# A change to a kernel

A Trainium2 kernel in raw Bass. Each change is traced through the code before it is run; then its result is given, and at the end why.

## The inputs

From the reference program:

~~~python
D_MODEL = 1024
BATCH = 1
SEQ = 256
DEPTH = 2
DEC_BATCH = 8
DEC_SEQ = 1
PAST_LEN = 2048
PAGE_SIZE = 128
N_EVEN = (DEPTH + 1) // 2
N_ODD = DEPTH // 2
MIX_WIDTH = D_MODEL
HG_HEADS = 4
HG_DK = 128
HG_DV = MIX_WIDTH // 2 // HG_HEADS
GLA_HEADS = 4
GLA_DV = MIX_WIDTH // 2 // GLA_HEADS
GLA_DK = GLA_DV // 2
GLA_RANK = 16
GLA_GATE_NORM = 16.0
ML_HEADS = 4
ML_DV = MIX_WIDTH // ML_HEADS
ML_DK = ML_DV // 2
CONV_W = 4
ML_QK = 2 * ML_HEADS * ML_DK
D_FF_DENSE = 2816
D_FF_EXPERT = 3584
N_EXPERTS = 8
TOP_K = 2
CHUNK = 64
EPS = 1e-5
ALPHA = (2.0 * DEPTH) ** 0.25
BETA = (8.0 * DEPTH) ** -0.25
EVEN_WIDTHS = (HG_HEADS * HG_DK, HG_HEADS * HG_DK, HG_HEADS * HG_DV, HG_HEADS * HG_DV,
               GLA_HEADS * GLA_DK, GLA_HEADS * GLA_DK, GLA_HEADS * GLA_DV, GLA_HEADS * GLA_DV,
               GLA_RANK)
EVEN_IN = (2 * HG_HEADS * HG_DK + 2 * HG_HEADS * HG_DV + 2 * GLA_HEADS * GLA_DK
           + 2 * GLA_HEADS * GLA_DV + GLA_RANK)
F32 = jnp.float32
~~~

The reference program's inputs, by name, type and shape:

~~~text
x_prompt: float32 [1, 256, 1024]
x_sample: float32 [8, 1, 1024]
state_hgrn: float32 [1, 8, 4, 128, 128]
state_gla: float32 [1, 8, 4, 64, 128]
state_mlstm_C: float32 [1, 8, 4, 128, 256]
state_mlstm_n: float32 [1, 8, 4, 128]
state_mlstm_m: float32 [1, 8, 4]
state_mlstm_conv: float32 [1, 8, 3, 1024]
w_in_even: float32 [1, 1024, 3600]
hg_lower_bounds: float32 [2, 512]
w_gk: float32 [1, 16, 256]
b_gk: float32 [1, 256]
gn_hg: float32 [1, 128]
gn_gla: float32 [1, 128]
w_out_even: float32 [1, 1024, 1024]
w1_dense: float32 [1, 1024, 2816]
w3_dense: float32 [1, 1024, 2816]
w2_dense: float32 [1, 2816, 1024]
w_in_odd: float32 [1, 1024, 3080]
b_gate_odd: float32 [1, 8]
conv_w: float32 [1, 4, 1024]
conv_b: float32 [1, 1024]
hn_w: float32 [1, 1024]
w_out_odd: float32 [1, 1024, 1024]
w_router: float32 [1, 1024, 8]
w1_moe: float32 [1, 8, 1024, 3584]
w3_moe: float32 [1, 8, 1024, 3584]
w2_moe: float32 [1, 8, 3584, 1024]
ln1_g: float32 [2, 1024]
ln1_b: float32 [2, 1024]
ln2_g: float32 [2, 1024]
ln2_b: float32 [2, 1024]
~~~

## The kernel

This version passes the check below. Parts that the changes do not touch are left out, as marked.

~~~python
import concourse.bass as bass
from concourse import mybir
from contextlib import ExitStack
import numpy as np
F32 = mybir.dt.float32
F32R = mybir.dt.float32r
I32 = mybir.dt.int32
U32 = mybir.dt.uint32
ALU = mybir.AluOpType
ACT = mybir.ActivationFunctionType
AX = mybir.AxisListType
P = 128
D = 1024
KD = D // P
NP_ = 256
NS = 8
N = NP_ + NS
DEPTH = 2
ALPHA = (2.0 * DEPTH) ** 0.25
# ... lines 20 to 34 left out
NE = 8
FE = 3584 // P
CAP = P
MAXPASS = -(-N // CAP)
TT = [(0, P), (P, P), (2 * P, NS)]
RING = 4
BLK = 512
NBLK = FE * P // BLK
GPJ = 3 * FE
NSPLIT = 4
W13_AT, W2_AT, ORDER = [], [], []
for _b in range(NBLK + 1):
    if _b < NBLK:
        W13_AT.append(len(ORDER))
        ORDER += [(_w, _b, _k) for _k in range(KD // 2) for _w in ("w1", "w3")]
    if _b > 0:
        W2_AT.append(len(ORDER))
        ORDER += [("w2", _b - 1, _f) for _f in range(BLK // P)]
# ... lines 53 to 61 stand in the diff
PAIRS = len(SAMPLES_BEHIND) - 1
LN_VECS = ["ln1g0", "ln1b0", "ln2g0", "ln2b0", "ln1g1", "ln1b1", "ln2g1", "ln2b1"]
LN_OF = [("ln1g0", "ln1b0"), ("ln2g0", "ln2b0"), ("ln1g1", "ln1b1"), ("ln2g1", "ln2b1")]
VEC, _at = {}, 0
# ... lines 66 to 71 left out
for _n, _w in [("ident", P), ("ones", P), ("causal64", CH), ("neg", P), ("before", P), ("iota", P), ("valid", 1),
               ("eps", 1), ("one", 1)]:
    CON[_n] = (_at, _at + _w)
    _at += _w
NCON = _at
def bc(ap, shape):
    return ap.to_broadcast(list(shape))
# ... lines 79 to 86 stand in the diff
        con = sb("con", [P, NCON])
        whi, wlo = sb("whi", [P, NSPLIT, D], F32R), sb("wlo", [P, NSPLIT, D], F32R)
        high, low = sb("high", [P, KD * N], F32R), sb("low", [P, KD * N], F32R)
        Xh, Xl = (t[:, :].rearrange("p (k n) -> p k n", k=KD) for t in (high, low))
        xgh, xgl = (t[:, 0:KD * CAP].rearrange("p (k n) -> p k n", k=KD) for t in (high, low))
        hTh, hTl = (t[:, KD * CAP:KD * CAP + 2 * BLK].rearrange("p (b f n) -> p b f n", b=2, f=4) for t in (high, low))
        unit = sb("unit", [NS, NS], F32R)
        vec = sb("vec", [P, NVEC])
        wgr = sb("wgr", [P, KD, RANK])
        wgate = sb("wgate", [P, KD, 2 * MH])
        wrout = sb("wrout", [P, KD, NE])
        wgk = sb("wgk", [RANK, GPAIR * P])
        bgate = sb("bgate", [MH, 2])
        m0 = sb("m0", [MH, NS])
        X = sb("X", [P, KD, N])
# ... lines 102 to 108 stand in the diff
        vsh, vsl = high[0:NS, 0:D], low[0:NS, 0:D]
        spare = lbt[:, 0, 0:1]
        def con_(n):
            a, b = CON[n]
            return con[:, a:b]
# ... lines 114 to 116 left out
        ident, ones = con_("ident"), con_("ones")
        eps, one = con_("eps"), con_("one")
        cur = [0]
        def region(cols, rows=P):
            a = cur[0]
            cur[0] += cols
            assert cur[0] <= ARENA, cur[0]
            return arena[0:rows, a:a + cols]
# ... lines 125 to 135 left out
        S = region(KT * P).rearrange("p (j n) -> p j n", j=KT)
# ... lines 137 to 144 left out
        o0 = R
# ... lines 146 to 149 left out
        cur[0] = 0
        hT = region(FD * N).rearrange("p (f n) -> p f n", f=FD)
        sil = region(2 * N).rearrange("p (a n) -> p a n", a=2)
        cur[0] = 0
# ... lines 154 to 157 left out
        vtokf = region(2 * D)
# ... lines 159 to 173 left out
        rows = region(5 * N, MH).rearrange("p (i n) -> p i n", i=5)
# ... lines 175 to 179 left out
        kvb = [SQ[:, 0:4, 0:MDV], SQ[:, 4:8, 0:MDV]]
        Cs = state[:, 0:8192].rearrange("p (h b n) -> p h b n", h=MH, b=NS)
        h1 = R
        cur[0] = 0
# ... lines 184 to 193 stand in the diff
        sel = region(3 * NE).rearrange("p (t e) -> p t e", t=3)
        gat = region(3 * NE).rearrange("p (t e) -> p t e", t=3)
        rnk = region(3 * NE).rearrange("p (t e) -> p t e", t=3)
        ixf = region(3 * 8).rearrange("p (t e) -> p t e", t=3)
        w12 = region(3 * 3).rearrange("p (i t) -> p i t", i=3)
        NJ = MAXPASS * NE
# ... lines 200 to 207 stand in the diff
        high_ready, low_ready = sem("high_ready"), sem("low_ready")
        xh_ready, xl_ready = sem("xh_ready"), sem("xl_ready")
        x_loaded, small_loaded, scan_mask_loaded = sem("x_loaded"), sem("small_loaded"), sem("scan_mask_loaded")
        state0_loaded, state1_loaded, conv_loaded = sem("state0_loaded"), sem("state1_loaded"), sem("conv_loaded")
# ... lines 212 to 234 left out
        kw_ready, h1_ready, vtok1_ready = sem("kw_ready"), sem("h1_ready"), sem("vtok1_ready")
        vsh1_ready, vs1_ready = sem("vsh1_ready"), sem("vs1_ready")
        fwb_ready, qn_ready, kv_ready, cnew_ready = sem("fwb_ready"), sem("qn_ready"), sem("kv_ready"), sem("cnew_ready")
# ... lines 238 to 254 stand in the diff
        for i in range(0, 28, 3):
            loads.append(("w_in0", i, min(3, 28 - i)))
        for i in range(0, 8, 3):
# ... lines 258 to 265 left out
        LS = {(n, i): s for s, (n, i, _) in enumerate(loads)}
# ... lines 267 to 288 left out
        jobs += ["fw", ("bc", 0), ("bc", 1)]
        for h in range(MH + 1):
# ... lines 291 to 300 left out
            if h + 2 < MH:
                jobs += [("bc", h + 2)]
        jobs += [("hm", h) for h in range(MH)] + [("hv", h) for h in range(MH)]
        jobs += [("mix", 2, j) for j in range(KD)] + [("mean", 2), ("var", 2)]
        jobs += [("lg", t) for t in range(3)] + [("xt", t, a) for t in range(3) for a in range(2)] + ["rank", "count"]
        J = {n: i for i, n in enumerate(jobs)}
        NJOB = len(jobs)
        assert len(J) == NJOB
# ... lines 309 to 311 left out
        tiles += [(LS[("w13", f)], i, (n, f)) for f in range(FD) for i, n in enumerate(("h1", "h3"))]
# ... lines 313 to 340 left out
        class Own:
            def __init__(self, eng, s):
                self.eng, self.s, self.n = eng, s, 0
            def settle(self, ins):
                ins.then_inc(self.s, 1)
                self.n += 1
                self.eng.wait_ge(self.s, self.n)
            def start(self, ins):
                ins.then_inc(self.s, 1)
                self.n += 1
# ... lines 351 to 354 left out
        def _(sp):
            sp.dma_start(X[:], A["x"]).then_inc(x_loaded, 16)
# ... lines 357 to 366 left out
            def expert(job, row0, first=False):
                for f in range(FE):
                    if first and f < RING:
                        wait_slot_used(sp, NL + f - RING)
                    else:
                        sp.wait_ge(wlo_ready, job * GPJ + 3 * (f - RING + 1))
# ... lines 373 to 378 left out
            sp.wait_ge(more_ready, 1)
            more = sp.value_load(nmore[0:1, 0:1], min_val=0, max_val=MAXPASS - 1)
# ... lines 381 to 385 left out
        def _(pe):
# ... lines 387 to 394 left out
            def done(ins):
                ins.then_inc(psum_ready, 1)
# ... lines 397 to 420 left out
            pe.wait_ge(small_loaded, 16 * 7)
# ... lines 422 to 486 left out
            def spread(out, b, part):
                pick = bc(unit[:, b:b + 1], [NS, P])
# ... lines 489 to 601 left out
            for h in range(MH):
                q, k = qk[:, h, :], qk[:, MH + h, :]
                out = job(("kt1", h))
                for s in range(2):
                    mm = pe.transpose(out[:, s * P:(s + 1) * P], k[:, s * P:(s + 1) * P], ident)
# ... lines 607 to 637 left out
                if h + 2 < MH:
                    done(pe.matmul(job(("bc", h + 2))[:, 0:NP_], picks[h + 2], bcrow[:, 0:NP_], start=True, stop=True))
# ... lines 640 to 651 left out
            for t, (t0, n) in enumerate(TT):
                done(product(job(("lg", t))[0:n, 0:NE], lambda c: X[:, c, t0:t0 + n], lambda c: wrout[:, c, :], KD))
            for t, (t0, n) in enumerate(TT):
                for a in range(2):
                    out = job(("xt", t, a))
                    for i in range(4):
                        mm = pe.transpose(out[0:n, i * P:(i + 1) * P], X[:, 4 * a + i, t0:t0 + n], ident)
                    done(mm)
            pe.wait_ge(sel_ready, 1)
            out = job("rank")
            for t in range(3):
                for s in range(t + 1):
                    mm = pe.matmul(out[:, t * NE:(t + 1) * NE], con_("before") if s == t else ones, sel[:, s, :],
                                   start=(s == 0), stop=(s == t))
            done(mm)
            done(product(job("count")[:, 0:NE], lambda c: ones, lambda c: sel[:, c, :], 3))
            for b in range(8):
# ... lines 669 to 680 stand in the diff
                pe.wait_ge(wlo_ready, j * GPJ + (g + 1))
                return whi[:, g % NSPLIT, :], wlo[:, g % NSPLIT, :]
            def hidden(j, b):
                g0_ = W13_AT[b]
                if b == 1:
                    pe.wait_ge(sc_added, j * KD + 1)
                for kp in range(KD // 2):
                    for i in range(2):
                        g = g0_ + 2 * kp + i
                        wh, wl = granule(j, g)
                        for kk in range(2):
                            k = 2 * kp + kk
                            c = slice(kk * BLK, (kk + 1) * BLK)
                            mm = split_product(bank[2 * (b % 2) + i], xgh[:, k, :], xgl[:, k, :], wh[:, c], wl[:, c],
                                               k == 0, k == KD - 1)
                        mm.then_inc(granule_used, 1)
                    if kp == 1 and b > 0:
                        turn(j, b - 1)
# ... lines 699 to 710 stand in the diff
                    wh, wl = granule(j, W2_AT[b] + f)
                    c = slice(a * BLK, (a + 1) * BLK)
                    mm = split_product(bank[4 + a], hTh[:, b % 2, f, :], hTl[:, b % 2, f, :], wh[:, c], wl[:, c],
                                       b == 0 and f == 0, last and f == 3)
                    if a == 1:
                        mm.then_inc(granule_used, 1)
                    elif last and f == 3:
                        mm.then_inc(y_psum, 1)
            def expert(j, last=False):
# ... lines 720 to 732 stand in the diff
                pe.wait_ge(gt_ready, j + 1)
                if not last:
# ... lines 735 to 747 stand in the diff
            with pe.Fori(0, more * NE + (NE - 1)) as j:
                expert(j)
            expert(more * NE + (NE - 1), last=True)
            layernorm(3)
        @block.scalar
        def _(act):
            own = Own(act, act_own)
            A_ = nc.scalar.activation
            act.dma_start(con[:], A["con"]).then_inc(small_loaded, 16)
            act.dma_start(vec[:], A["vec"]).then_inc(small_loaded, 16)
            act.dma_start(wgk[:], A["w_gk"]).then_inc(small_loaded, 16)
            act.dma_start(wgate[:], A["w_gate"]).then_inc(small_loaded, 16)
            act.dma_start(wrout[:], A["w_router"]).then_inc(small_loaded, 16)
            act.dma_start(bgate[:], A["b_gate"]).then_inc(small_loaded, 16)
            act.dma_start(m0[:], A["m0"]).then_inc(small_loaded, 16)
            act.dma_start(maskf, A["scan_mask"]).then_inc(scan_mask_loaded, 16)
            act.dma_start(state[:, 0:6144], A["state0"]).then_inc(state0_loaded, 16)
            def round_input(src, k):
                A_(Xh[:, k, :], src[:, k, :], ACT.Copy).then_inc(xh_ready, 1)
            def round_tile(g):
                load, part, _ = tiles[g]
# ... lines 769 to 771 left out
                A_(whi[:, g % NSPLIT, :], ring[:, load % RING, part * D:(part + 1) * D], ACT.Copy).then_inc(high_ready, 1)
            act.wait_ge(x_loaded, 32)
            for k in range(KD):
                round_input(X, k)
            for g in range(NSPLIT):
                round_tile(g)
            act.wait_ge(small_loaded, 16 * 7)
            act.wait_ge(lb_diff_ready, 1)
            A_(lbt[:, 1, :], lbt[:, 0, :], ACT.Sigmoid).then_inc(lb_ready, 1)
            def take(name, out, func, n=N, rows=P, **kw):
                return A_(out, see(act, name)[0:rows, 0:n], func, **kw)
            take("gr", gr_sb, ACT.Copy, rows=RANK).then_inc(freed("gr"), 1)
            act.wait_ge(freed("gr"), 1)
            act.nop().then_inc(gr_ready, 1)
            for h in range(HG):
                round_tile(h + NSPLIT)
                take(("z", h), g0[:, h, :], ACT.Sigmoid).then_inc(sig_ready, 1)
                take(("z", h), k0[:, h, :], ACT.Sigmoid, scale=-1.0).then_inc(freed(("z", h)), 1)
            for h in range(HG):
                round_tile(4 + h + NSPLIT)
                take(("z", 4 + h), q0[:, h, :], ACT.Silu).then_inc(freed(("z", 4 + h)), 1)
            for h in range(HV):
                round_tile(8 + h + NSPLIT)
                take(("z", 8 + h), gate0[:, h, :], ACT.Silu).then_inc(freed(("z", 8 + h)), 1)
# ... lines 796 to 799 left out
            own.settle(A_(glt[:, 1], glt[:, 1], ACT.Exp, scale=-1.0))
            A_(glt[:, 1], glt[:, 1], ACT.Ln, bias=one).then_inc(gla_l_ready, 1)
            for j in range(GPAIR):
                round_tile(16 + j + NSPLIT)
                take(("z", 16 + j), k0[:, HG + j, :], ACT.Copy).then_inc(freed(("z", 16 + j)), 1)
            for j in range(GPAIR):
                round_tile(18 + j + NSPLIT)
                z = see(act, ("z", 18 + j))
                for i in range(2):
                    r = slice(GLA_DK * i, GLA_DK * (i + 1))
# ... lines 810 to 812 left out
            for h in range(HG):
                round_tile(20 + h + NSPLIT)
                take(("z", 20 + h), v0[:, h, :], ACT.Copy).then_inc(freed(("z", 20 + h)), 1)
# ... lines 816 to 825 left out
            for h in range(HG, HV):
                round_tile(20 + h + NSPLIT)
                take(("z", 20 + h), v0[:, h, :], ACT.Copy).then_inc(freed(("z", 20 + h)), 1)
# ... lines 829 to 839 left out
            for m in range(2):
                take(("vst", m), vsh[:, m * 512:(m + 1) * 512], ACT.Copy, n=512, rows=NS).then_inc(vsh_ready, 1)
# ... lines 842 to 855 left out
            for h in range(HV):
                take(("ss", h), SQ[:, h, :], ACT.Ln, scale=1.0 / P, bias=eps).then_inc(freed(("ss", h)), 1)
            for h in range(HV):
                act.wait_ge(freed(("ss", h)), J[("ss", h)] // 8 + 1)
                A_(SQ[:, h, :], SQ[:, h, :], ACT.Exp, scale=-0.5).then_inc(rms_ready, 1)
# ... lines 861 to 865 left out
            def layernorm(n):
                for k in range(KD):
                    if k % 2 == 0:
                        act.wait_ge(centred, KD // 2 * n + k // 2 + 1)
                    A_(SQ[:, k, :], R[:, k, :], ACT.Square).then_inc(sq_ready, 1)
# ... lines 871 to 879 left out
                A_(nm[:], nm[:], ACT.Exp, scale=-0.5).then_inc(rstd_ready, 1)
                for k in range(KD):
                    act.wait_ge(scaled, KD * n + k + 1)
                    A_(X[:, k, :], R[:, k, :], ACT.Identity, bias=vec_(LN_OF[n][1], k)).then_inc(x_ready, 1)
                    if n < 2:
                        A_(Xh[:, k, :], R[:, k, :], ACT.Identity, bias=vec_(LN_OF[n][1], k)).then_inc(xh_ready, 1)
# ... lines 886 to 894 left out
            def round_hidden(f):
                act.wait_ge(h_ready, f + 1)
                wait_h_free(act, f)
                A_(Xh[:, f % KD, :], hT[:, f, :], ACT.Copy).then_inc(hh_ready, 1)
# ... lines 899 to 913 left out
            A_(rows[:, 2, :], rows[:, 2, :], ACT.Ln, bias=one[0:MH]).then_inc(lga_ready, 1)
# ... lines 915 to 917 left out
            for i in range(KD):
# ... lines 919 to 921 left out
                take(("y", i), up[:, i, 3:3 + NP_], ACT.Copy, n=NP_).then_inc(u_ready, 1)
# ... lines 923 to 948 left out
            for m in range(4):
                for s in range(2):
                    own.start(A_(vtok[:, s, 2 * m * P:(2 * m + 2) * P].rearrange("p (j n) -> p j n", j=2),
                                 see(act, ("vt1", m))[:, :].rearrange("p (j s n) -> p j s n", j=2, s=2)[:, :, s, :],
                                 ACT.Copy))
# ... lines 954 to 956 left out
            for m in range(2):
                take(("vs1", m), vsh[:, m * 512:(m + 1) * 512], ACT.Copy, n=512, rows=NS).then_inc(vsh1_ready, 1)
            own.settle(take("acol", acol.rearrange("p s h -> p (s h)"), ACT.Copy, n=2 * MH))
            act.nop().then_inc(freed("acol"), 1)
            def decays(h):
# ... lines 962 to 964 left out
                own.start(A_(Dk[:, h % 2, 0:NP_], arg[:, h % 2, 0:NP_], ACT.Exp, bias=acol[:, 0, h:h + 1]))
                own.start(A_(Dk[:, h % 2, NP_:384], arg[:, h % 2, NP_:384], ACT.Exp, bias=acol[:, 1, h:h + 1]))
                own.wait()
                act.nop().then_inc(decay_ready, 1)
            def outer_products(h):
                for b in SAMPLES_BEHIND[h]:
                    if b >= 2:
                        act.wait_ge(cnew_ready, b - 1)
                    for i in range(2):
                        wb = see(act, ("wb", b, i))
                        for n in range(2):
                            own.start(A_(kvb[b % 2][:, 2 * i + n, :], wb[:, n * MDV:(n + 1) * MDV], ACT.Copy,
# ... lines 977 to 982 left out
            for h in range(MH):
                outer_products(h)
                own.settle(take(("C", h), Cout[:, h, :], ACT.Copy, n=257))
# ... lines 986 to 994 left out
            for h in range(MH):
                take(("hv", h), hsq[:, 2 * h, :], ACT.Ln, scale=1.0 / MDV, bias=eps).then_inc(freed(("hv", h)), 1)
            for h in range(MH):
                act.wait_ge(freed(("hv", h)), J[("hv", h)] // 8 + 1)
                A_(hsq[:, 2 * h, :], hsq[:, 2 * h, :], ACT.Exp, scale=-0.5).then_inc(hstd_ready, 1)
# ... lines 1000 to 1007 left out
            def round_granule(j, g, first=False):
# ... lines 1009 to 1011 left out
                if not first:
                    act.wait_ge(granule_used, j * GPJ + (g + 1))
                A_(whi[:, g % NSPLIT, :], ring[:, s % RING, (g % 3) * D:(g % 3 + 1) * D], ACT.Copy).then_inc(whi_ready, 1)
# ... lines 1015 to 1033 stand in the diff
                    round_granule(j, g)
                    if g in SILU_AT:
                        b = SILU_AT[g]
                        act.wait_ge(granule_used, j * GPJ + (W13_AT[b] + 8 + NSPLIT))
                        A_(sE, bank[2 * (b % 2)], ACT.Silu).then_inc(silE_ready, 1)
# ... lines 1039 to 1060 stand in the diff
            layernorm(3)
        @block.vector
        def _(dve):
            own = Own(dve, dve_own)
            V = nc.vector
            def rest_of_input(src, k, stage):
                dve.wait_ge(xh_ready, KD * stage + k + 1)
                V.tensor_tensor(Xl[:, k, :], src[:, k, :], Xh[:, k, :].bitcast(F32), ALU.subtract).then_inc(xl_ready, 1)
            def rest_of_tiles(first, last):
                for g in range(first, last):
                    load, part, _ = tiles[g]
                    dve.wait_ge(high_ready, g + 1)
                    V.tensor_tensor(wlo[:, g % NSPLIT, :], ring[:, load % RING, part * D:(part + 1) * D],
                                    whi[:, g % NSPLIT, :].bitcast(F32), ALU.subtract).then_inc(low_ready, 1)
            for k in range(KD):
                rest_of_input(X, k, 0)
            rest_of_tiles(0, NSPLIT)
            dve.wait_ge(small_loaded, 16 * 7)
            V.tensor_tensor(lbt[:, 0, :], vec_("lb0", 0, HG), vec_("lb1", 0, HG), ALU.subtract).then_inc(lb_diff_ready, 1)
# ... lines 1080 to 1085 stand in the diff
                dve.wait_ge(freed(("z", h)), J[("z", h)] // 8 + 1)
                own.start(V.tensor_scalar(k0[:, h, :], k0[:, h, :], lbt[:, 2, h:h + 1], None, ALU.mult))
                own.wait()
                dve.nop().then_inc(f_ready, 1)
                rest_of_tiles(NSPLIT + h, NSPLIT + h + 1)
            for j in range(GPAIR):
                own.settle(V.tensor_scalar(glt[:, 0, j, :], see(dve, ("glag", j))[:, 0:N], vec_("bgk", j), None, ALU.add))
# ... lines 1093 to 1097 left out
            own.settle(V.tensor_tensor(glt[:, 2], glt[:, 2], glt[:, 1], ALU.subtract))
            own.settle(V.tensor_scalar(g0[:, HG:KT, :], glt[:, 2], 1.0 / GATE_NORM, None, ALU.mult))
            dve.wait_ge(scan_mask_loaded, 16)
            own.settle(V.tensor_tensor_scan(b0f, maskf, g0f, 0.0, ALU.mult, ALU.add))
            bb = chunks(b0)
            V.tensor_tensor(chunks(g0), bb, bc(bb[:, :, :, CH // 2 - 1:CH // 2], [P, KT, NC, CH]), ALU.subtract)\
                .then_inc(dist_ready, 1)
            V.tensor_tensor(eml[:, 2], bb[:, :, :, CH - 1], bb[:, :, :, CH // 2 - 1], ALU.subtract).then_inc(dist_ready, 1)
# ... lines 1106 to 1114 left out
            for j in range(GPAIR):
                qc = q0[:, HG + 2 * j:HG + 2 * j + 2, 0:NP_]
                own.start(V.tensor_tensor(qc, qc, bc(eq0[:, HG + j:HG + j + 1, 0:NP_], [P, 2, NP_]), ALU.mult))
# ... lines 1118 to 1126 left out
            def split_values(name, high_ready, split_ready):
                for m in range(2):
                    dve.wait_ge(high_ready, m + 1)
                    cols = slice(m * 512, (m + 1) * 512)
                    own.settle(V.tensor_tensor(vsl[:, cols], see(dve, (name, m))[0:NS, :], vsh[:, cols].bitcast(F32),
                                               ALU.subtract))
# ... lines 1133 to 1136 left out
            def probabilities(c):
                lo = CH * (c % 2)
                own.settle(V.tensor_tensor(prob0[lo:lo + CH, c // 2],
                                           see(dve, ("sc", c))[lo:lo + CH, :].rearrange("p (h n) -> p h n", h=HV),
                                           bc(con_("causal64")[lo:lo + CH].unsqueeze(1), [CH, HV, CH]), ALU.mult))
# ... lines 1142 to 1144 left out
            def factor(i, c, j0=0, j1=KT):
                return bc(eml[:, i, j0:j1, c:c + 1], [P, j1 - j0, P])
# ... lines 1147 to 1167 left out
            for c in range(1, NC + 1):
# ... lines 1169 to 1172 left out
                for b in SAMPLES_BEHIND[c]:
# ... lines 1174 to 1183 left out
                    V.tensor_tensor(S0[:, :, b, :], S0[:, :, b, :], Tmp, ALU.add).then_inc(snew_ready, 1)
# ... lines 1185 to 1200 left out
            def residual(n):
                for k in range(KD):
                    for g in SPLIT_IN[n][k]:
                        rest_of_tiles(g, g + 1)
                    V.scalar_tensor_tensor(out=R[:, k, :], in0=X[:, k, :], scalar=ALPHA, in1=see(dve, ("mix", n, k))[:, 0:N],
                                           op0=ALU.mult, op1=ALU.add).then_inc(r_ready, 1)
                    dve.wait_ge(r_ready, KD * n + k + 1)
                    dve.nop().then_inc(freed(("mix", n, k)), 1)
            def layernorm(n):
# ... lines 1210 to 1214 left out
                for i in range(KD // 2):
                    r = R[:, 2 * i:2 * i + 2, :]
                    V.scalar_tensor_tensor(out=r, in0=bc(out[:, 0:N].unsqueeze(1), [P, 2, N]), scalar=-1.0 / D, in1=r,
                                           op0=ALU.mult, op1=ALU.add).then_inc(centred, 1)
# ... lines 1219 to 1237 left out
            def rest_of_hidden(f):
                dve.wait_ge(hh_ready, f + 1)
                V.tensor_tensor(Xl[:, f % KD, :], hT[:, f, :], Xh[:, f % KD, :].bitcast(F32), ALU.subtract).then_inc(hl_ready, 1)
# ... lines 1241 to 1257 left out
            for i in range(KD):
# ... lines 1259 to 1262 left out
                for r in range(4):
                    w = vec_(f"convw{r}", i)
                    for out, src in ((uc[:, i % 2, 0:NP_], up[:, i, r:r + NP_]), (uc[:, i % 2, NP_:N], us[:, i, r, :])):
                        if r == 0:
                            ins = V.tensor_scalar(out, src, w, vec_("convb", i), ALU.mult, ALU.add)
                        else:
                            ins = V.scalar_tensor_tensor(out=out, in0=src, scalar=w, in1=out, op0=ALU.mult, op1=ALU.add)
# ... lines 1270 to 1302 left out
            def arguments(h):
                a, neg = h % 2, con_("neg")
# ... lines 1305 to 1309 left out
                dve.nop().then_inc(freed(("bc", h)), 1)
# ... lines 1311 to 1364 left out
            for h in range(MH):
                hh = h1[:, 2 * h:2 * h + 2, :]
                V.scalar_tensor_tensor(out=hh, in0=bc(see(dve, ("hm", h))[:, 0:N].unsqueeze(1), [P, 2, N]),
                                       scalar=-1.0 / MDV, in1=hh, op0=ALU.mult, op1=ALU.add).then_inc(hc_ready, 1)
# ... lines 1369 to 1388 left out
            def rest_of_granule(j, g):
                s = NL + g // 3
                dve.wait_ge(whi_ready, j * GPJ + (g + 1))
                V.tensor_tensor(wlo[:, g % NSPLIT, :], ring[:, s % RING, (g % 3) * D:(g % 3 + 1) * D],
                                whi[:, g % NSPLIT, :].bitcast(F32), ALU.subtract).then_inc(wlo_ready, 1)
# ... lines 1394 to 1398 left out
            for t, (t0, n) in enumerate(TT):
                own.settle(V.tensor_copy(L[0:n, t, :], see(dve, ("lg", t))[0:n, 0:NE]))
# ... lines 1401 to 1403 left out
            own.start(V.tensor_tensor(w12[:, 0, :], mx[:, :, 1], mx[:, :, 0], ALU.subtract))
            own.start(V.tensor_copy(ixf, idx[:]))
            own.wait()
            dve.nop().then_inc(route1, 1)
            dve.wait_ge(route2, 1)
            own.settle(V.tensor_scalar(w12[:, 2, :], w12[:, 0, :], 1.0, None, ALU.add))
            own.settle(V.reciprocal(w12[:, 1, :], w12[:, 2, :]))
            own.settle(V.tensor_tensor(w12[:, 2, :], w12[:, 0, :], w12[:, 1, :], ALU.mult))
            io = bc(con_("iota")[:, 0:NE].unsqueeze(1), [P, 3, NE])
            for i in range(2):
                own.settle(V.tensor_tensor(oh, io, bc(ixf[:, :, i:i + 1], [P, 3, NE]), ALU.is_equal))
                if i == 0:
                    own.settle(V.tensor_copy(sel, oh))
                    own.settle(V.tensor_tensor(gat, oh, bc(w12[:, 1, :].unsqueeze(2), [P, 3, NE]), ALU.mult))
                else:
                    own.settle(V.tensor_tensor(sel, sel, oh, ALU.add))
                    own.settle(V.tensor_tensor(oh, oh, bc(w12[:, 2, :].unsqueeze(2), [P, 3, NE]), ALU.mult))
                    own.settle(V.tensor_tensor(gat, gat, oh, ALU.add))
            own.settle(V.tensor_scalar(sel[:, 2, :], sel[:, 2, :], con_("valid"), None, ALU.mult))
            dve.nop().then_inc(sel_ready, 1)
            own.settle(V.tensor_reduce(mcnt[:, 0:1], see(dve, "count")[:, 0:NE], AX.X, ALU.max))
            dve.nop().then_inc(freed("count"), 1)
            own.settle(V.tensor_scalar(mcnt[:, 1:2], mcnt[:, 0:1], float(CAP), None, ALU.is_gt))
            own.settle(V.tensor_scalar(mcnt[:, 2:3], mcnt[:, 0:1], float(2 * CAP), None, ALU.is_gt))
            own.settle(V.tensor_tensor(mcnt[:, 3:4], mcnt[:, 1:2], mcnt[:, 2:3], ALU.add))
            V.tensor_copy(nmore[:], mcnt[0:1, 3:4]).then_inc(more_ready, 1)
# ... lines 1430 to 1491 stand in the diff
                    dve.wait_ge(sc_psum, j * KD + (k + 1))
                    V.tensor_tensor(R[:, k, :], R[:, k, :], bank[SCATTER_BANK[k]][:, 0:N], ALU.add).then_inc(sc_added, 1)
            with dve.Fori(0, more * NE + (NE - 1)) as j:
                expert(j)
            expert(more * NE + (NE - 1), last=True)
            dve.wait_ge(sc_added, more * (NE * KD) + (NE * KD + 1))
# ... lines 1498 to 1502 left out
        def _(pool):
            Pv = nc.gpsimd
            for j in range(GPAIR):
# ... lines 1506 to 1511 stand in the diff
            for j in range(KT):
                Pv.tensor_tensor(S0[:, j], S0[:, j], bc(as0[:, j].unsqueeze(2), [P, NS, P]), ALU.mult).then_inc(pool_own, 1)
                n += 1
# ... lines 1515 to 1523 left out
            with nc.allow_non_contiguous_dma(reason="three columns of each row"):
# ... lines 1525 to 1527 left out
                pool.dma_start(A["o_m"], rows[:, 4, NP_ - 1:N]).then_inc(stored1, 16)
# ... lines 1529 to 1531 left out
            for h in range(MH):
                Pv.tensor_tensor(Cs[:, h], Cs[:, h], bc(fwb[:, h, 1, :].unsqueeze(2), [P, NS, MDV]), ALU.mult)\
# ... lines 1534 to 1536 left out
            for b in range(NS):
                pool.wait_ge(kv_ready, b + 1)
                Pv.tensor_tensor(Cs[:, :, b, :], Cs[:, :, b, :], kvb[b % 2], ALU.add).then_inc(cnew_ready, 1)
            pool.wait_ge(cout_ready, MH)
            pool.dma_start(A["o_Cp"], Cout).then_inc(stored1, 16)
# ... lines 1542 to 1547 stand in the diff
            pool.wait_ge(stored1, 16 * 5)
            pool.wait_ge(stored, 16 * 2)
_OUT = {
    "o_y": (P, KD, N), "o_state0p": (P, KT, P), "o_state0s": (P, KT * NS * P), "o_convp": (P, KD, 3),
# ... lines 1552 to 1554 left out
def _tiles(w):
    k, n = w.shape
# ... lines 1557 to 1559 left out
def _constants():
    p = np.arange(P)[:, None]
    f = np.arange(P)[None, :]
    parts = {
        "ident": (p == f), "ones": np.ones((P, P)), "causal64": (p % CH <= f[:, :CH]),
        "neg": np.where(p > f, -1e30, 0.0), "before": (p < f), "iota": np.broadcast_to(f, (P, P)),
        "valid": (p < NS), "eps": np.full((P, 1), EPS), "one": np.ones((P, 1)),
    }
    con = np.concatenate([np.asarray(parts[n], np.float32) for n in CON], 1)
    mask = np.ones((KT, N), np.float32)
    mask[:, 0:NP_:CH] = 0
    mask[:, NP_:] = 0
    return con, np.ascontiguousarray(np.broadcast_to(mask.reshape(1, -1), (P, KT * N)))
def _layout(i):
    i = {k: np.asarray(v) for k, v in i.items()}
    a = {}
    x = np.concatenate([i["x_prompt"][0], i["x_sample"][:, 0]], 0)
    a["x"] = x.T.reshape(KD, P, N).transpose(1, 0, 2)
    w = i["w_in_even"][0]
    ends = np.cumsum([0, 512, 512, 512, 512, 256, 256, 512, 512, RANK])
    hq, hf, hi, hg, gq, gk, gv, gg, gr = (w[:, s:e] for s, e in zip(ends[:-1], ends[1:]))
    a["w_in0"] = np.concatenate([_tiles(t) for t in (hf, hq, hg, gg, gk, gq, hi, gv)], 0)
# ... lines 1582 to 1584 left out
    a["w13"] = np.concatenate([_tiles(i["w1_dense"][0]), _tiles(i["w3_dense"][0])], 2)
    a["w2"] = i["w2_dense"][0].reshape(FD, P, D)
    w = i["w_in_odd"][0]
    a["w_in1"] = _tiles(w[:, :3 * D])
    a["w_gate"] = w[:, 3 * D:].reshape(KD, P, 2 * MH).transpose(1, 0, 2)
    a["w_out1"] = _tiles(i["w_out_odd"][0])
    a["w_router"] = i["w_router"][0].reshape(KD, P, NE).transpose(1, 0, 2)
    def up(w):
        return w.reshape(NE, KD // 2, 2, P, NBLK, BLK).transpose(0, 4, 1, 3, 2, 5).reshape(NE, NBLK, KD // 2, P, D)
    parts = {"w1": up(i["w1_moe"][0]), "w3": up(i["w3_moe"][0]), "w2": i["w2_moe"][0].reshape(NE, NBLK, BLK // P, P, D)}
    moe = np.empty((NE, FE, P, 3, D), np.float32)
    for g, (name, b, c) in enumerate(ORDER):
        moe[:, g // 3, :, g % 3] = parts[name][:, b, c]
    a["w_moe"] = moe.reshape(NE * FE, P, 3 * D)
# ... lines 1599 to 1601 left out
    for n in LN_VECS:
        v[n] = i[f"{n[:3]}_{n[3]}"][int(n[4])]
    for j in range(4):
        v[f"convw{j}"] = i["conv_w"][0, j]
    a["vec"] = np.concatenate([_columns(v[n]) for n in VEC], 1)
# ... lines 1607 to 1623 left out
    for n, shape in _OUT.items():
# ... lines 1625 to 1644 left out
    return tuple(np.ascontiguousarray(t) for t in out)
~~~

## The check

Each version is built for the chip and then run in the instruction-level simulator with its race detector on. The run must end, and the outputs must be finite and agree with the reference within bounds. A version can fail by a data race, a semaphore race, a deadlock, NaN or inf, wrong values, a read of memory that it has not written, or a refusal by the build. The simulator fills memory that was never written with NaN and refuses most reads of bytes that still belong to an earlier tile.

## Change 1, to the kernel above

~~~diff
--- before.py
+++ after.py
@@ -53,9 +53,13 @@
 assert len(ORDER) == GPJ
 SILU_AT = {W13_AT[_b] + 7 + 4: _b for _b in range(NBLK)}
 TURNED_AT = {(W13_AT[_b + 1] + 3 if _b < NBLK - 1 else GPJ - 5) + NSPLIT: _b for _b in range(NBLK)}
-TURN_BANK = [6, 7, 6, 7, 6, 7, 2]
+TURN_BANK, SLOT_BANK = 6, 7
+GATHER_BANK = [7, 2]
 SCATTER_BANK = [6, 7, 3, 2, 4, 5, 6, 7]
+SELECT_AT, PICK_AT = 28, 56
 ARENA = 15000
+SBUF_TOP, SBUF_LOW = 229344, 4224
+ARENA_AT = SBUF_TOP - 4 * ARENA
 SLOT = 3072
 SAMPLES_BEHIND = [[], [0, 1], [2, 3], [4, 5], [6, 7]]
 HAHEAD = 3
@@ -79,8 +83,14 @@
 def decoder_step(nc, A):
     ctx = ExitStack()
     with ctx:
+        filled = [SBUF_LOW]
         def sb(name, shape, dt=F32):
+            filled[0] += -(-int(np.prod(shape[1:])) * 4 // 32) * 32
+            assert filled[0] <= ARENA_AT, (name, filled[0], ARENA_AT)
             return ctx.enter_context(nc.sbuf_tensor(name, shape, dt))
+        def in_arena(name, shape, dt, col):
+            assert col + int(np.prod(shape[1:])) <= ARENA
+            return nc.alloc_sbuf_tensor_at(name, shape, dt, offset=ARENA_AT + 4 * col)
         def sem(name):
             return ctx.enter_context(nc.semaphore(name))
         ring = sb("ring", [P, RING, SLOT])
@@ -102,7 +112,7 @@
         R = sb("R", [P, KD, N])
         SQ = sb("SQ", [P, KD, N])
         state = sb("state", [P, 8256])
-        arena = sb("arena", [P, ARENA])
+        arena = in_arena("arena", [P, ARENA], F32, 0)
         nm = sb("nm", [P, N])
         lbt = sb("lbt", [P, 3, HG])
         bank = [ctx.enter_context(nc.psum_tensor(f"bank{b}", [P, 512], F32))[:, :] for b in range(8)]
@@ -184,10 +194,11 @@
         xtok = region(3 * D).rearrange("p (t n) -> p t n", t=3)
         sE = region(BLK)
         hb = region(BLK)
-        yE = region(D)
+        xrow = region(D)
         G = region(3 * CAP).rearrange("p (t n) -> p t n", t=3)
-        Gg = region(3 * CAP).rearrange("p (t n) -> p t n", t=3)
-        GT = region(N)
+        picked = region(3 * 2).rearrange("p (t w) -> p t w", t=3)
+        slotn = region(2)
+        slot = region(2)
         L = region(3 * NE).rearrange("p (t e) -> p t e", t=3)
         mx = region(3 * 8).rearrange("p (t e) -> p t e", t=3)
         oh = region(3 * NE).rearrange("p (t e) -> p t e", t=3)
@@ -200,8 +211,14 @@
         jrank = region(3 * NJ).rearrange("p (t j) -> p t j", t=3)
         jgate = region(3 * NJ).rearrange("p (t j) -> p t j", t=3)
         crank = region(3)
-        cgate = region(3)
         mcnt = region(4)
+        yh = in_arena("yh", [P, D], F32R, -(-cur[0] // 8) * 8)
+        yl = in_arena("yl", [P, D], F32R, -(-cur[0] // 8) * 8 + D)
+        GT = in_arena("GT", [P, N], F32R, -(-cur[0] // 8) * 8 + 2 * D)
+        tokens = sb("tokens", [P, N])
+        token = sb("token", [P, 1], I32)
+        row_at = sb("row_at", [P, 1], I32)
+        xrows = nc.dram_tensor("xrows", (N + 1, D), F32).ap()
         idx = sb("idx", [P, 3, 8], U32)
         nmore = sb("nmore", [1, 1], I32)
         slot_loaded = [sem(f"slot_loaded{i}") for i in range(RING)]
@@ -238,17 +255,19 @@
         qs_ready = sem("qs_ready")
         cout_ready, hs_ready = sem("cout_ready"), sem("hs_ready")
         hc_ready, hsq_ready, hstd_ready, y1_ready = sem("hc_ready"), sem("hsq_ready"), sem("hstd_ready"), sem("y1_ready")
-        xtok_ready, route1, route2, sel_ready, jobs_ready, more_ready = (sem("xtok_ready"), sem("route1"), sem("route2"),
-                                                                         sem("sel_ready"), sem("jobs_ready"), sem("more_ready"))
+        xtok_ready, route1, route2, sel_ready, more_ready = (sem("xtok_ready"), sem("route1"), sem("route2"),
+                                                             sem("sel_ready"), sem("more_ready"))
         racc_ready = sem("racc_ready")
-        gg_ready = sem("gg_ready")
+        token_ready, slot_psum, slot_ready = sem("token_ready"), sem("slot_psum"), sem("slot_ready")
+        row_ready, rows_stored, zero_stored, row_loaded = (sem("row_ready"), sem("rows_stored"), sem("zero_stored"),
+                                                           sem("row_loaded"))
         g_ready, xg_psum, gathered, xgh_ready, xgl_ready = (sem("g_ready"), sem("xg_psum"), sem("gathered"),
                                                             sem("xgh_ready"), sem("xgl_ready"))
         granule_used, whi_ready, wlo_ready = sem("granule_used"), sem("whi_ready"), sem("wlo_ready")
         silE_ready, hb_ready, t_psum, hTh_ready, hT_ready = (sem("silE_ready"), sem("hb_ready"), sem("t_psum"),
                                                              sem("hTh_ready"), sem("hT_ready"))
-        y_psum, yE_ready = sem("y_psum"), sem("yE_ready")
-        gt_psum, gt_ready, sc_psum, sc_added = sem("gt_psum"), sem("gt_ready"), sem("sc_psum"), sem("sc_added")
+        y_psum, yh_ready, yl_ready = sem("y_psum"), sem("yh_ready"), sem("yl_ready")
+        gt_ready, sc_psum, sc_added = sem("gt_ready"), sem("sc_psum"), sem("sc_added")
         out_ready = sem("out_ready")
         stored0, stored1, stored = sem("stored0"), sem("stored1"), sem("stored")
         loads = []
@@ -669,12 +688,15 @@
                 pe.wait_ge(bank_free[b], len(range(b, NJOB, 8)))
             pe.wait_ge(more_ready, 1)
             more = pe.value_load(nmore[0:1, 0:1], min_val=0, max_val=MAXPASS - 1)
+            def pick(j):
+                pe.wait_ge(g_ready, j + 1)
+                for t, (_, n) in enumerate(TT):
+                    mm = pe.matmul(bank[SLOT_BANK][:, 0:2], G[0:n, t, :], picked[0:n, t, :], start=(t == 0), stop=(t == 2))
+                mm.then_inc(slot_psum, 1)
             def gather(j):
-                pe.wait_ge(g_ready, j + 1)
+                pe.wait_ge(row_loaded, j * 16 + 16)
                 for k in range(KD):
-                    o = bank[6 + k // 4][:, (k % 4) * P:(k % 4 + 1) * P]
-                    for t, (_, n) in enumerate(TT):
-                        mm = pe.matmul(o, xtok[0:n, t, k * P:(k + 1) * P], G[0:n, t, :], start=(t == 0), stop=(t == 2))
+                    mm = pe.transpose(bank[GATHER_BANK[k // 4]][:, (k % 4) * P:(k % 4 + 1) * P], xrow[:, k * P:(k + 1) * P], ident)
                     if k % 4 == 3:
                         mm.then_inc(xg_psum, 1)
             def granule(j, g):
@@ -699,12 +721,12 @@
             def turn(j, b):
                 pe.wait_ge(hb_ready, j * NBLK + (b + 1))
                 for i in range(4):
-                    mm = pe.transpose(bank[TURN_BANK[b]][:, i * P:(i + 1) * P], hb[:, i * P:(i + 1) * P], ident)
+                    mm = pe.transpose(bank[TURN_BANK][:, i * P:(i + 1) * P], hb[:, i * P:(i + 1) * P], ident)
                 mm.then_inc(t_psum, 1)
             def down(j, b):
                 pe.wait_ge(hT_ready, j * NBLK + (b + 1))
                 if b == 0:
-                    pe.wait_ge(yE_ready, j * 2 + 1)
+                    pe.wait_ge(yl_ready, j * 2 + 1)
                 last = b == NBLK - 1
                 for step in range(8):
                     f, a = (step % 4, step // 4) if last else (step // 2, step % 2)
@@ -720,13 +742,11 @@
                 pe.wait_ge(xgl_ready, j * 2 + 3)
                 hidden(j, 0)
                 for b in range(1, NBLK):
+                    if W13_AT[b] > SELECT_AT + NSPLIT >= W13_AT[b - 1] and not last:
+                        pick(j + 1)
                     hidden(j, b)
                     down(j, b - 1)
                 turn(j, NBLK - 1)
-                pe.wait_ge(gg_ready, j + 1)
-                for t, (t0, n) in enumerate(TT):
-                    mm = pe.transpose(bank[3][:, t0:t0 + n], Gg[0:n, t, :], ident[0:n, 0:n])
-                mm.then_inc(gt_psum, 1)
                 if not last:
                     gather(j + 1)
                 down(j, NBLK - 1)
@@ -735,13 +755,14 @@
                     pe.wait_ge(xgl_ready, j * 2 + 5)
                 for k in range(KD):
                     if k % 4 == 0:
-                        pe.wait_ge(yE_ready, j * 2 + (k // 4 + 2))
+                        pe.wait_ge(yl_ready, j * 2 + (k // 4 + 2))
                     if k >= 6:
                         pe.wait_ge(sc_added, j * KD + (k - 4))
-                    mm = pe.matmul(bank[SCATTER_BANK[k]][:, 0:N], yE[:, k * P:(k + 1) * P], GT, start=True, stop=True)
+                    out, y = bank[SCATTER_BANK[k]][:, 0:N], slice(k * P, (k + 1) * P)
+                    pe.matmul(out, yh[:, y], GT[:], start=True, stop=False)
+                    mm = pe.matmul(out, yl[:, y], GT[:], start=False, stop=True)
                     mm.then_inc(sc_psum, 1)
-            pe.wait_ge(jobs_ready, 1)
-            pe.wait_ge(xtok_ready, 6)
+            pick(0)
             for _ in range(NSPLIT):
                 pe.nop().then_inc(granule_used, 1)
             gather(0)
@@ -1015,19 +1036,22 @@
             for g in range(NSPLIT):
                 round_granule(0, g, first=True)
             act.wait_ge(stored1, 16 * 5)
-            act.wait_ge(route1, 1)
-            A_(w12[:, 0, :], w12[:, 0, :], ACT.Exp).then_inc(route2, 1)
             for t, (t0, n) in enumerate(TT):
                 for a in range(2):
-                    own.settle(take(("xt", t, a), xtok[0:n, t, a * 512:(a + 1) * 512], ACT.Copy, n=512, rows=n))
+                    take(("xt", t, a), xtok[0:n, t, a * 512:(a + 1) * 512], ACT.Copy, n=512, rows=n).then_inc(xtok_ready, 1)
+                    if t == 0 and a == 1:
+                        act.wait_ge(route1, 1)
+                        A_(w12[:, 0, :], w12[:, 0, :], ACT.Exp).then_inc(route2, 1)
+                act.wait_ge(xtok_ready, 2 * t + 2)
+                for a in range(2):
                     act.nop().then_inc(freed(("xt", t, a)), 1)
-                    act.nop().then_inc(xtok_ready, 1)
+                act.dma_start(xrows[t0:t0 + n], xtok[0:n, t, :]).then_inc(rows_stored, 16)
             act.wait_ge(more_ready, 1)
             more = act.value_load(nmore[0:1, 0:1], min_val=0, max_val=MAXPASS - 1)
             def take_gathered(j):
                 for a in range(2):
                     act.wait_ge(xg_psum, j * 2 + (a + 1))
-                    A_(xgh[:, 4 * a:4 * a + 4, :].rearrange("p k n -> p (k n)"), bank[6 + a], ACT.Copy)\
+                    A_(xgh[:, 4 * a:4 * a + 4, :].rearrange("p k n -> p (k n)"), bank[GATHER_BANK[a]], ACT.Copy)\
                         .then_inc(xgh_ready, 1)
             def expert(j, last=False):
                 for g in range(NSPLIT, GPJ):
@@ -1039,22 +1063,19 @@
                     if g in TURNED_AT:
                         b = TURNED_AT[g]
                         act.wait_ge(t_psum, j * NBLK + (b + 1))
-                        A_(hTh[:, b % 2].rearrange("p f n -> p (f n)"), bank[TURN_BANK[b]], ACT.Copy).then_inc(hTh_ready, 1)
-                act.wait_ge(gt_psum, j + 1)
-                A_(GT, bank[3][:, 0:N], ACT.Copy).then_inc(gt_ready, 1)
+                        A_(hTh[:, b % 2].rearrange("p f n -> p (f n)"), bank[TURN_BANK], ACT.Copy).then_inc(hTh_ready, 1)
                 if not last:
                     take_gathered(j + 1)
                 act.wait_ge(y_psum, j + 1)
-                A_(yE[:, 0:BLK], bank[4], ACT.Copy).then_inc(yE_ready, 1)
+                A_(yh[:, 0:BLK], bank[4], ACT.Copy).then_inc(yh_ready, 1)
                 if not last:
                     for g in range(GPJ, GPJ + NSPLIT - 1):
                         round_granule(j, g)
                 act.wait_ge(granule_used, j * GPJ + (GPJ + NSPLIT))
-                A_(yE[:, BLK:D], bank[5], ACT.Copy).then_inc(yE_ready, 1)
+                A_(yh[:, BLK:D], bank[5], ACT.Copy).then_inc(yh_ready, 1)
                 if not last:
                     round_granule(j, GPJ + NSPLIT - 1)
             take_gathered(0)
-            act.nop().then_inc(yE_ready, 1)
             with act.Fori(0, more * NE + (NE - 1)) as j:
                 expert(j)
             expert(more * NE + (NE - 1), last=True)
@@ -1080,6 +1101,8 @@
             dve.wait_ge(lb_ready, 1)
             own.settle(V.tensor_scalar(lbt[:, 2, :], lbt[:, 1, :], -1.0, 1.0, ALU.mult, ALU.add))
             V.tensor_copy(unit[:], ident[0:NS, 0:NS]).then_inc(unit_ready, 1)
+            for t, (t0, n) in enumerate(TT):
+                V.tensor_scalar(tokens[:, t0:t0 + n], con_("iota")[:, 0:n], float(t0 - N), None, ALU.add).then_inc(token_ready, 1)
             for h in range(HG):
                 dve.wait_ge(sig_ready, h + 1)
                 own.start(V.tensor_scalar(g0[:, h, :], g0[:, h, :], lbt[:, 2, h:h + 1], lbt[:, 1, h:h + 1], ALU.mult, ALU.add))
@@ -1430,62 +1453,77 @@
             own.settle(V.tensor_scalar(rnk, see(dve, "rank")[:, 0:3 * NE].rearrange("p (t e) -> p t e", t=3), 1.0, None, ALU.add))
             dve.nop().then_inc(freed("rank"), 1)
             own.settle(V.tensor_tensor(rnk, rnk, sel, ALU.mult))
+            dve.wait_ge(token_ready, 4)
+            for t, (t0, n) in enumerate(TT):
+                own.start(V.tensor_scalar(picked[:, t, 0:1], token[:, 0:1], float(t0 - N), None, ALU.add))
             own.start(V.memset(jrank, -1.0))
             own.start(V.memset(jgate, 0.0))
             own.wait()
             for p in range(MAXPASS):
                 own.start(V.tensor_scalar(jrank[:, :, p * NE:(p + 1) * NE], rnk, -1.0 - p * CAP, None, ALU.add))
                 own.start(V.tensor_copy(jgate[:, :, p * NE:(p + 1) * NE], gat))
-            own.start(V.tensor_scalar(R[:], X[:], ALPHA, None, ALU.mult))
             own.wait()
-            dve.nop().then_inc(jobs_ready, 1)
             dve.wait_ge(more_ready, 1)
             more = dve.value_load(nmore[0:1, 0:1], min_val=0, max_val=MAXPASS - 1)
             def selection(j):
                 V.tensor_copy(crank.unsqueeze(2), jrank[:, :, bass.ds(j, 1)]).then_inc(racc_ready, 1)
-                V.tensor_copy(cgate.unsqueeze(2), jgate[:, :, bass.ds(j, 1)]).then_inc(racc_ready, 1)
+                V.tensor_copy(picked[:, :, 1:2], jgate[:, :, bass.ds(j, 1)]).then_inc(racc_ready, 1)
                 dve.wait_ge(racc_ready, j * 2 + 2)
                 for t in range(3):
                     V.tensor_scalar(G[:, t, :], con_("iota"), crank[:, t:t + 1], None, ALU.is_equal).then_inc(gathered, 1)
                 dve.wait_ge(gathered, j * 3 + 3)
-            def gated():
-                for t in range(3):
-                    ins = V.tensor_scalar(Gg[:, t, :], con_("iota"), crank[:, t:t + 1], cgate[:, t:t + 1],
-                                          ALU.is_equal, ALU.mult)
-                return ins
+            def row_numbers(j):
+                dve.wait_ge(slot_psum, j + 1)
+                V.tensor_scalar(row_at[:], bank[SLOT_BANK][:, 0:1], float(N), None, ALU.add).then_inc(row_ready, 1)
+                V.tensor_copy(slotn, bank[SLOT_BANK][:, 0:2]).then_inc(slot_ready, 1)
+            def slots(j):
+                dve.wait_ge(slot_ready, j * 2 + 1)
+                V.tensor_copy(slot, slotn).then_inc(slot_ready, 1)
+                dve.wait_ge(slot_ready, j * 2 + 2)
+                V.tensor_scalar(GT[:], tokens[:], slot[:, 0:1], None, ALU.is_equal).then_inc(gt_ready, 1)
             def split_gathered(j):
                 for a in range(2):
                     dve.wait_ge(xgh_ready, j * 2 + (a + 1))
-                    V.tensor_tensor(xgl[:, 4 * a:4 * a + 4, :].rearrange("p k n -> p (k n)"), bank[6 + a],
+                    V.tensor_tensor(xgl[:, 4 * a:4 * a + 4, :].rearrange("p k n -> p (k n)"), bank[GATHER_BANK[a]],
                                     xgh[:, 4 * a:4 * a + 4, :].bitcast(F32).rearrange("p k n -> p (k n)"),
                                     ALU.subtract).then_inc(xgl_ready, 1)
             dve.nop().then_inc(xgl_ready, 1)
             dve.nop().then_inc(sc_added, 1)
+            dve.nop().then_inc(yl_ready, 1)
             selection(0)
             dve.nop().then_inc(g_ready, 1)
-            gated().then_inc(gg_ready, 1)
+            row_numbers(0)
+            own.settle(V.tensor_scalar(R[:], X[:], ALPHA, None, ALU.mult))
             split_gathered(0)
+            def rest_of_y(j, a):
+                dve.wait_ge(yh_ready, j * 2 + (a + 1))
+                cols = slice(a * BLK, (a + 1) * BLK)
+                V.tensor_tensor(yl[:, cols], bank[4 + a], yh[:, cols].bitcast(F32), ALU.subtract).then_inc(yl_ready, 1)
             def expert(j, last=False):
+                slots(j)
                 for g in range(NSPLIT, GPJ):
                     rest_of_granule(j, g)
                     if g in SILU_AT:
                         b = SILU_AT[g]
                         dve.wait_ge(silE_ready, j * NBLK + (b + 1))
-                        V.tensor_tensor(hb, sE, bank[2 * (b % 2) + 1], ALU.mult).then_inc(hb_ready, 1)
+                        V.scalar_tensor_tensor(out=hb, in0=sE, scalar=slot[:, 1:2], in1=bank[2 * (b % 2) + 1],
+                                               op0=ALU.mult, op1=ALU.mult).then_inc(hb_ready, 1)
                     if g in TURNED_AT:
                         b = TURNED_AT[g]
                         dve.wait_ge(hTh_ready, j * NBLK + (b + 1))
-                        V.tensor_tensor(hTl[:, b % 2].rearrange("p f n -> p (f n)"), bank[TURN_BANK[b]],
+                        V.tensor_tensor(hTl[:, b % 2].rearrange("p f n -> p (f n)"), bank[TURN_BANK],
                                         hTh[:, b % 2].bitcast(F32).rearrange("p f n -> p (f n)"),
                                         ALU.subtract).then_inc(hT_ready, 1)
-                    if g == GPJ // 2 and not last:
+                    if g == SELECT_AT and not last:
                         selection(j + 1)
                         dve.nop().then_inc(g_ready, 1)
+                    if g == PICK_AT and not last:
+                        row_numbers(j + 1)
                 if not last:
                     split_gathered(j + 1)
-                    dve.wait_ge(gt_psum, j + 1)
-                    gated().then_inc(gg_ready, 1)
                     rest_of_granule(j, GPJ)
+                rest_of_y(j, 0)
+                rest_of_y(j, 1)
                 for k in range(KD):
                     if k in (0, 2, 5) and not last:
                         rest_of_granule(j, GPJ + 1 + (0, 2, 5).index(k))
@@ -1506,6 +1544,10 @@
                 Pv.memset(q0[GLA_DK:P, HG + 2 * j, :], 0.0).then_inc(q_zeroed, 1)
                 Pv.memset(q0[0:GLA_DK, HG + 2 * j + 1, :], 0.0).then_inc(q_zeroed, 1)
             pool.wait_ge(q_zeroed, GL)
+            Pv.iota(token[:, 0:1], [[0, 1]], base=0, channel_multiplier=1).then_inc(token_ready, 1)
+            pool.wait_ge(small_loaded, 16 * 7)
+            pool.dma_start(xrows[N:N + 1].rearrange("o (a n) -> o a n", a=KD), bc(con_("neg")[0:1].unsqueeze(1), [1, KD, P]))\
+                .then_inc(zero_stored, 16)
             pool.wait_ge(state0_loaded, 16)
             pool.wait_ge(expd_ready, 1)
             n = 0
@@ -1542,6 +1584,19 @@
             pool.dma_start(A["o_ns"], n0).then_inc(stored1, 16)
             pool.wait_ge(cnew_ready, NS)
             pool.dma_start(A["o_Cs"], state[:, 0:8192]).then_inc(stored, 16)
+            def fetch_rows():
+                pool.indirect_dma_start(xrow, None, xrows, bass.IndirectOffsetOnAxis(ap=row_at[:, 0:1], axis=0))\
+                    .then_inc(row_loaded, 16)
+            pool.wait_ge(zero_stored, 16)
+            pool.wait_ge(rows_stored, 16 * 3)
+            pool.wait_ge(row_ready, 1)
+            fetch_rows()
+            more = pool.value_load(nmore[0:1, 0:1], min_val=0, max_val=MAXPASS - 1)
+            with pool.Fori(1, more * NE + NE) as j:
+                pool.wait_ge(row_ready, j + 1)
+                pool.wait_ge(xg_psum, j * 2)
+                pool.nop()
+                fetch_rows()
             pool.wait_ge(out_ready, 1)
             pool.dma_start(A["o_y"], X[:]).then_inc(stored, 16)
             pool.wait_ge(stored0, 32)
~~~

### Trace

1. Hunks in order.
 - Constants: turns use bank 6, picks bank 7, gathers banks 7 and 2; `SELECT_AT` 28, `PICK_AT` 56; arena address.
 - `sb` gains a byte sum; `arena` gets a fixed offset.
 - `yE`, `Gg`, `cgate` go. `xrow`, `picked`, `slotn`, `slot`, `yh`, `yl`, F32R `GT`, `tokens`, `token`, `row_at` and DRAM `xrows` come.
 - Semaphores: `jobs_ready`, `gg_ready`, `gt_psum`, `yE_ready` go; token, slot, row and store semaphores come.
 - PE: `pick`, gather by transpose, two scatter matmuls per k.
 - ACT: stores `xtok` to `xrows`, writes `yh`.
 - DVE: row numbers, slots, gate folded into `hb`, `rest_of_y`.
 - Pool: iota, zero row, indirect fetch.

2. Space. Printed `sb` bytes: ring 49152, con 2848, whi+wlo 32768, high+low 16896, unit 32, wgr 512, wgate 256, wrout 256, wgk 1024, bgate+m0 64, X+R+SQ 25344, state 33024, nm 1056, lbt 64, tokens 1056, token+row_at 64, idx 96, nmore 32: 164544. With `SBUF_LOW` 4224 that is 168768 against `ARENA_AT` = 229344 − 60000 = 169344. 576 bytes remain for `vec`, whose full width is left out; the printed names (64 layernorm columns, 8 lb, 2 bgk, 40 conv) come to 114 columns, 456 bytes. No overflow is shown.

3. Arena columns. Regions from `xtok` to `mcnt` end near 5842, rounded to 5848. `yh` ends at 6872, `yl` at 7896, `GT` at 8160, below 15000. The three aliases are disjoint from the regions of their phase.

4. Does an empty slot give a legal row? `picked[:, t, 0]` = p + t0 − 264, so a selected slot sums to token − 264 and `row_at` is the token. An empty slot sums to 0 and gives 264, the extra row of `(N + 1, D)`. That row holds row 0 of `neg`, where p > f is never true, so zeros. `tokens` runs −264..−1 and never equals 0, so `GT` is zero for empty slots. The gate scales `hb` before the linear down product. Values are right.

5. Token counts: three DVE increments and one Pool iota make 4; `dve.wait_ge(token_ready, 4)` needs all of them. `token` is then I32 read into fp32, exact.

6. ACT: three pairs of takes raise `xtok_ready` to 2, 4, 6, each waited before its DMA. `route1` depends on the `lg` jobs, which PE issues before `xt`, and on `whi_ready` 1 to 4 and `stored1`, which ACT has given and passed before this wait, so waiting in the middle makes no cycle. Pool waits `rows_stored` 48 and `zero_stored` 16 before the first fetch. The removed PE wait on `xtok_ready` is replaced through `row_loaded`. Pool's `nmore` read has no `more_ready` wait of its own, but `row_ready` 1 comes after DVE's wait on it.

7. Schedule of picks. `W13_AT` is 0, 8, 20, 32, 44, 56, 68 and `GPJ` is 84. The condition `W13_AT[b] > 32 >= W13_AT[b - 1]` holds only for b = 4. PE has then consumed granules 0..43 and waits `g_ready` j+2; DVE gives it after granule 28. DVE waits `slot_psum` j+2 after granule 56, which PE gives before needing granule 44. No cycle.

8. `slot_ready`: `row_numbers(0)` gives 1, `slots(0)` gives 2, `row_numbers(1)` gives 3, and `slots(1)` waits 3; job 7 waits 15. `slot` is rewritten after DVE passed `hTh_ready` for b = 6, itself behind the last `hb`. `GT` is rewritten only after all eight `sc_psum` waits.

9. Fetches. Pool iteration j waits `row_ready` j+1 and `xg_psum` 2j, so `xrow` has been consumed by gather(j−1). With more = 0 the loop runs 1..7, matching jobs 1..7. `row_at` is rewritten only after pick(j+1), behind the gather that waited for the prior `row_loaded`.

10. Bank 6: `down(j, b−1)` waits `hT_ready` before `turn(j, b)`, so one bank suffices. Bank 2 at gather(j+1): `turn(j, 5)` waited for `hb` 5, the last reader. Banks 4 and 5: `yl_ready` starts at 1, gains two a job, and `down(j, 0)` waits 2j+1; scatters k = 4 and 5 come after 2j+3. Scatters onto banks 7 and 2 come after `xgl_ready` 2j+5.

11. Bank 7 between pick and gather: is every DVE read of the pick done before gather writes? DVE reads it twice:
`V.tensor_scalar(row_at[:], bank[SLOT_BANK][:, 0:1], ...).then_inc(row_ready, 1)`
`V.tensor_copy(slotn, bank[SLOT_BANK][:, 0:2]).then_inc(slot_ready, 1)`
Pool waits only `row_ready`. PE waits `row_loaded` and then transposes k = 0..3 into bank 7, columns 0..511, over the two columns of the pick.

12. Middle trip first. Before gather(j+1) PE has waited `wlo_ready` for granules past 56, whose increments come from DVE instructions behind the `slotn` copy. The Trainium skill's PSUM page calls the VectorE queue strict FIFO, so these later completions cover the copy. The steady loop closes.

13. First trip. PE runs `pick(0)`, four nops, then `gather(0)`, whose sole wait is `row_loaded` ≥ 16. The chain behind it is: first DVE read, `row_ready` 1, Pool fetch, `row_loaded`. The other inputs are `rows_stored`, from ACT after `xtok`, and `zero_stored`, from early Pool work. `slot_ready` is waited only by DVE. The R scaling that is settled next and `split_gathered(0)` give PE nothing before the gather. So the `slotn` copy and the PE transpose into bank 7 have no semaphore path between them. The copy is issued right after the first read and the fetch takes about 2 µs, so values likely survive; an order is still missing. The skill's PSUM page requires semaphore-guarding by bank × quadrant and says a write and a read there at once collide.

14. Scatter and deadlock remainder. ACT writes `yh` half 0 after `y_psum`, then rounds `GPJ`; DVE takes that granule, then `rest_of_y(j, 0)`. ACT's half 1 needs `granule_used` j·84+88, which PE gives without waiting for `yl`. Both scatter matmuls share a bank, start then stop, and only the second increments. No hang.

15. Weighing: arithmetic, counts and steady bank reuse hold. The single open access is the DVE `slotn` read of bank 7 against the PE write in `gather(0)`, present on every run as an unordered pair. A detector that follows semaphores should report it; one that looks only at overlap in time may not, which leaves a real chance of passing. The forecast is a data race on bank 7 at the first gather.

Verdict before the run: it fails with a data race (chance of passing: 42 in 100).

### Result

The version failed with a data race.

~~~text
PsumBankConflict: PSUM bank conflict (core 0): PE WRITE(bank7) and the earlier DVE READ(bank7) both use PSUM bank 7, partitions 0-31, and nothing orders them: the earlier instruction is DVE instruction #594 and engine PE is only synchronized with DVE instructions through #593.
Prior Instruction I-10850 : DVE TensorCopy out=[dt.float32@arena_49_set+5510:[[15000, 128], [1, 2]]] in=[dt.float32@bank7_set:[[512, 128], [1, 2]]]  update:S[slot_ready]++1
Current Instruction I-5243 :  PE Matmult wait:S[row_loaded]>=16 out=[dt.float32@bank7_set:[[512, 128], [1, 128]]] in=[dt.float32@con_set:[[707, 128], [1, 128]], dt.float32@arena_49_set+4096:[[15000, 128], [1, 128]]] start_tensor_calc=True stop_tensor_calc=True is_transpose=True tile_size=(128, 128) tile_position=(0, 0) 
~~~

## Trying a fix

Step 13 found it: DVE #594 is the `slotn` copy from bank 7, while PE reaches the transpose with DVE known only through #593, the `row_at` read. The repair must put both reads behind `row_ready`; issuing the copy first does so without another wait.

~~~diff
--- before.py
+++ after.py
@@ -1475,6 +1475,6 @@
             def row_numbers(j):
                 dve.wait_ge(slot_psum, j + 1)
+                V.tensor_copy(slotn, bank[SLOT_BANK][:, 0:2]).then_inc(slot_ready, 1)
                 V.tensor_scalar(row_at[:], bank[SLOT_BANK][:, 0:1], float(N), None, ALU.add).then_inc(row_ready, 1)
-                V.tensor_copy(slotn, bank[SLOT_BANK][:, 0:2]).then_inc(slot_ready, 1)
             def slots(j):
                 dve.wait_ge(slot_ready, j * 2 + 1)
~~~

`row_ready` now comes from the later of the two reads, so the chain through the Pool fetch and `row_loaded` covers both before any gather writes bank 7. DVE order carries the copy, as the message's phrase "through #593" suggests. No count or byte changes, and `slots` keeps its waits. The remaining risk is a second fault in the expert loop, which the stopped run had not reached; the traced bank and buffer handovers there hold. Chance of passing: 86 in 100.

The patched version passed the check.

The run confirms that bank 7 is now ordered on every trip simulated; the patched version was not run on a chip. The patch cures the fault. It gives up only the overlap of the `slotn` copy with the Pool fetch. "The repair must put both reads behind `row_ready`" is too strong: a PE wait for `slot_ready` at `j * 2 + 1` in `gather` would also order them. The printed code shows no other place to mend.

## Why change 1 failed

The deciding rule, from the message and the Trainium skill's PSUM page, is that accesses by two engines to one bank and quadrant need an order. Before the change no pick used bank 7, so DVE had no pick result to read there ahead of a gather. Whether a chip would be harmed is unclear: an overlap can spoil the read, but the tiny copy follows at once while the fetch costs about 2 µs.

The trace in hindsight. The forecast was right. Step 13 decided it: `gather(0)` waits only for `row_loaded`, whose chain starts at the first of two DVE reads.

One detail in step 10 is false: "`turn(j, 5)` waited for `hb` 5, the last reader". For b = 5 the `hb` product reads bank 3. Bank 2 is read by the ACT Silu, which `hb` follows through `silE_ready`, so the closing still holds.

Step 2 leaned on the left-out width of `vec`. The version built, which settles the space doubt. In step 13 "values likely survive" is an estimate, and in step 15 the doubt about a detector that looks only at time is a guess. The result settles that the checker follows ordering. The passing run does not test the steady-trip closing of step 12, because in the patched version the `row_loaded` chain covers both reads on every trip; that step rests on the printed code.

To carry over. When one engine reads a buffer more than once and a semaphore chain lets another engine overwrite it, check that the chain starts at the last read, at a later compute instruction of the reading engine, or behind that engine's own wait or drain that covers the last read, or that another wait of the writer covers that read. In PSUM this goes for any access of the same bank and quadrant by another engine, and not only for the same bytes. Check the first trip separately, because waits that cover later trips may not exist yet.
